# A change to a kernel

A Trainium2 kernel in Tile. Each change is traced through the code before it is run; then its result is given, and at the end why.

## The inputs

From the reference program:

~~~python
D_MODEL = 1024
BATCH = 1
SEQ = 1024
DEPTH = 2
CTX_LEN = 256
GRID_W = 64
EPS = 1e-6
N_MOD = 6
HEAD_DIM = 64
ATTN_WIDTH = D_MODEL // 2
N_HEADS = ATTN_WIDTH // HEAD_DIM
N_KV_HEADS = 2
Q_PER_KV = N_HEADS // N_KV_HEADS
ROPE_THETA = 10000.0
ATTN_BLOCK = 128
SSD_WIDTH = D_MODEL - ATTN_WIDTH
SSD_HEAD_DIM = 64
SSD_HEADS = SSD_WIDTH // SSD_HEAD_DIM
SSD_GROUPS = 2
HEADS_PER_GROUP = SSD_HEADS // SSD_GROUPS
D_STATE = 128
CONV_WIDTH = 5
SSD_CHUNK = 128
D_FF = -(-8 * D_MODEL // (3 * 256)) * 256
Q_DIM = N_HEADS * HEAD_DIM
KV_DIM = N_KV_HEADS * HEAD_DIM
BC_DIM = SSD_GROUPS * D_STATE
XBC_DIM = SSD_WIDTH + 2 * BC_DIM
IN_DIM = Q_DIM + 2 * KV_DIM + SSD_WIDTH + XBC_DIM + SSD_HEADS
IN_SPLITS = (Q_DIM, Q_DIM + KV_DIM, Q_DIM + 2 * KV_DIM, Q_DIM + 2 * KV_DIM + SSD_WIDTH,
             Q_DIM + 2 * KV_DIM + SSD_WIDTH + XBC_DIM)
kernel_name = 'hybrid_attn_ssd_dit_trunk'
_drawn_inputs = setup_inputs
def setup_inputs(seed: int = 0) -> dict:
    key = jax.random.key(seed)
    ks = jax.random.split(key, 24)
    f32 = jnp.float32
    L = DEPTH
    def nrm(k, shape, scale):
        return jax.random.normal(k, shape, f32) * scale
    def gain(k, shape):
        return 1.0 + 0.05 * jax.random.normal(k, shape, f32)
    dt0 = jnp.exp(jax.random.uniform(ks[14], (L, 2, SSD_HEADS), f32, math.log(1e-3), math.log(1e-1)))
    dt_bias = dt0 + jnp.log(-jnp.expm1(-dt0))
    a_log = jnp.log(jax.random.uniform(ks[15], (L, 2, SSD_HEADS), f32, 1.0, 16.0))
    nk = jax.random.split(ks[6], 4)
    return {
        'x': nrm(ks[0], (BATCH, SEQ, D_MODEL), 1.0),
        'c': nrm(ks[1], (BATCH, D_MODEL), 1.0),
        'ctx': nrm(ks[2], (BATCH, CTX_LEN, D_MODEL), 1.0),
        'c_ctx': nrm(ks[3], (D_MODEL,), 1.0),
        'w_mod': nrm(ks[4], (L, D_MODEL, N_MOD * D_MODEL), 0.5 * D_MODEL ** -0.5),
        'b_mod': nrm(ks[5], (L, N_MOD * D_MODEL), 0.02),
        'norm_mix_pre': gain(nk[0], (L, D_MODEL)),
        'norm_mix_post': gain(nk[1], (L, D_MODEL)),
        'norm_ffn_pre': gain(nk[2], (L, D_MODEL)),
        'norm_ffn_post': gain(nk[3], (L, D_MODEL)),
        'w_in': nrm(ks[10], (L, D_MODEL, IN_DIM), D_MODEL ** -0.5),
        'q_norm': gain(ks[11], (L, HEAD_DIM)),
        'k_norm': gain(ks[12], (L, HEAD_DIM)),
        'conv_w': nrm(ks[13], (L, CONV_WIDTH, XBC_DIM), CONV_WIDTH ** -0.5),
        'conv_b': nrm(ks[16], (L, XBC_DIM), 0.02),
        'dt_bias_fwd': dt_bias[:, 0],
        'dt_bias_bwd': dt_bias[:, 1],
        'a_log_fwd': a_log[:, 0],
        'a_log_bwd': a_log[:, 1],
        'd_skip': 1.0 + 0.1 * jax.random.normal(ks[17], (L, SSD_HEADS), f32),
        'ssd_norm': gain(ks[18], (L, SSD_WIDTH)),
        'w_out': nrm(ks[19], (L, D_MODEL, D_MODEL), D_MODEL ** -0.5),
        'w_gate': nrm(ks[20], (L, D_MODEL, D_FF), D_MODEL ** -0.5),
        'w_up': nrm(ks[21], (L, D_MODEL, D_FF), D_MODEL ** -0.5),
        'w_down': nrm(ks[22], (L, D_FF, D_MODEL), D_FF ** -0.5),
    }
def setup_inputs(seed=0):
    import zlib
    import numpy as np
    out = dict(_drawn_inputs(seed))
    spreads = {}
    factors = {'ctx': 5.034,
     'norm_ffn_post': 2.768,
     'q_norm': 8.0,
     'k_norm': 8.0,
     'conv_b': 5.386,
     'd_skip': 3.893,
     'ssd_norm': 2.801}
    for name, (base, spread) in spreads.items():
        noise = np.random.default_rng([zlib.crc32(name.encode()), seed]).standard_normal(out[name].shape)
        drawn = base * np.exp(spread * noise) if base else spread * noise
        out[name] = jnp.asarray(drawn.astype(out[name].dtype))
    for name, factor in factors.items():
        out[name] = (out[name] * factor).astype(out[name].dtype)
    return out
~~~

## The kernel

This version passes the check below. Parts that the changes do not touch are left out, as marked.

~~~python
import itertools
from contextlib import ExitStack
import numpy as np
import concourse.bass as bass
import concourse.bacc as bacc
import concourse.tile as tile
from concourse import mybir
F32 = mybir.dt.float32
F32R = mybir.dt.float32r
AF = mybir.ActivationFunctionType
ALU = mybir.AluOpType
AX = mybir.AxisListType
PSUM = bass.MemoryType.PSUM
DRAM = bass.MemoryType.DRAM
P = 128
D = 1024
KT = D // P
CTX = 256
LAT = 1024
TOK = CTX + LAT
NT = TOK // P
NCT = CTX // P
DEPTH = 2
NH = 8
HD = 64
DFF = 2816
NFF = DFF // P
EPS = 1e-6
ROWW = CTX + LAT + 6
XW = D
# ... lines 31 to 47 left out
class Trunk:
    def __init__(self, nc, tc, es, I, out):
        self.nc, self.tc, self.es, self.I, self.out = nc, tc, es, I, out
        pool = lambda name, **kw: es.enter_context(tc.tile_pool(name=name, reuse_waits="tile", **kw))
# ... lines 52 to 58 left out
        self.psm = es.enter_context(tc.tile_pool(name="psm", bufs=1, space=PSUM, reuse_waits="tile"))
        self.grp = pool("grow", bufs=1)
        self.dr = es.enter_context(tc.tile_pool(name="dr", bufs=1, space=DRAM))
        c = self.cst.tile([P, 6 * P + 2 * NT], F32, name="cst_all")
# ... lines 63 to 65 left out
        self.pick = self.cst.tile([64, 2 * NT], F32R, name="pick")
        nc.vector.tensor_copy(self.pick, c[0:64, 6 * P:6 * P + 2 * NT])
        ir = self.cst.tile([P, P], F32R, name="ident_r")
        nc.vector.tensor_copy(ir, self.ident)
        self.ident_r = ir
        self.junk = self.cst.tile([P, 512], F32, name="junk")
        self.mhalf = self.cst.tile([P, 16], F32, name="mhalf")
        nc.gpsimd.memset(self.mhalf, -0.5)
        d = lambda name, shape: self.dr.tile(shape, F32, name=name)
        self.mod_d = [d(f"mod{l}", [2, 6 * D]) for l in range(DEPTH)]
        self.x_d = [d(f"xs{i}", [TOK, D]) for i in range(2 * DEPTH)]
# ... lines 77 to 79 left out
        self.k_d = [d(f"k{l}", [P, 2, TOK]) for l in range(DEPTH)]
        self.v_d = [d(f"v{l}", [NT, P, 256]) for l in range(DEPTH)]
        self.ea_d = [d(f"ea{l}", [2, NT, 8, P]) for l in range(DEPTH)]
        self.h_d = [d(f"hs{l}", [NT, P, 2, 512]) for l in range(DEPTH)]
        self.mix_d = [d(f"mix{l}", [NT, P, 1024]) for l in range(DEPTH)]
        self.cols = {}
    def psw(self):
        return self.psm.tile([P, 512], F32, tag="w", bufs=5, name="ps_w")
    def pss(self):
        return self.psm.tile([P, 512], F32, tag="s", bufs=3, name="ps_s")
    def x(self, dt=F32, n=D):
        t = self.xp.tile([P, XW], F32, tag="x", name="xt")
        return t[:, :n] if dt is F32 else t[:, :n].bitcast(dt)
    def s2(self, dt=F32, n=512):
        t = self.s2p.tile([P, 512], F32, tag="s2", name="s2t")
        return t[:, :n] if dt is F32 else t[:, :n].bitcast(dt)
    def split(self, hi, lo, src, eng=None):
        self.nc.scalar.copy(hi, src)
        (eng or self.nc.vector).tensor_tensor(lo, src, hi.bitcast(F32), op=ALU.subtract)
    RING = 5
    def unit(self, parts, shape, dst=None, eng=None):
        nc = self.nc
        n = int(np.prod(shape))
        r = self.raw.tile([P, 1024], F32, tag="raw", name="raw_t")
        rv = r[:, :n].rearrange("p (a b) -> p a b", a=shape[0])
        for sl, ap in parts:
            nc.sync.dma_start(rv[:, :, sl], ap)
        w = dst if dst is not None else self.wr.tile([P, 2, 1024], F32R, tag="w", name="w_t")
        self.split(w[:, 0, :n], w[:, 1, :n], r[:, :n], eng)
        return w[:, :, :n].rearrange("p s (a b) -> p s a b", a=shape[0])
    def plan(self):
        I = self.I
        seq = []
        kp = lambda w, a, b: w[:, a:b].rearrange("(k p) n -> p k n", p=P)
        def chunk(l, name, c0, n, extra=None):
            w = I["w_in"][l]
            for i in range(KT // 2):
                rows = w[i * 2 * P:(i + 1) * 2 * P]
                parts = [(slice(0, n), kp(rows, c0, c0 + n))]
                m = n
                if extra:
                    parts.append((slice(n, n + extra[1]), kp(rows, extra[0], extra[0] + extra[1])))
                    m = n + extra[1]
                seq.append(((l, name, i), parts, (2, m)))
        for l in range(DEPTH):
            for ct in range(8):
                c0 = 1280 + ct * P
                seq.append(((l, "xbc", ct), [(slice(0, P), kp(I["w_in"][l], c0, c0 + P))], (KT, P)))
            chunk(l, "kv", 512, 256, (2304, 8))
            chunk(l, "q", 0, 512)
            chunk(l, "z", 768, 512)
            for kt in range(self.RING):
                seq.append(((l, "o", kt), [(slice(0, 1024), I["w_out"][l][kt * P:(kt + 1) * P, :].unsqueeze(1))], (1, 1024)))
            for grp in range(2 if l == 0 else 1):
                order = [("g", 0), ("u", 0), ("d", 0)]
                for ff in range(1, NFF):
                    order += [("g", ff), ("u", ff), ("d", ff)]
                for kind, ff in order:
                    if kind == "d":
                        seq.append(((l, kind, grp, ff), [(slice(0, 1024), I["w_down"][l][ff * P:(ff + 1) * P, :].unsqueeze(1))], (1, 1024)))
                    else:
                        w = I["w_gate" if kind == "g" else "w_up"][l]
                        seq.append(((l, kind, grp, ff), [(slice(0, P), kp(w, ff * P, (ff + 1) * P))], (KT, P)))
        self.seq, self.nemit, self.freed, self.U = seq, 0, set(), {}
    def pump(self):
        while self.nemit < len(self.seq):
            i = self.nemit
            if i >= self.RING and self.seq[i - self.RING][0] not in self.freed:
                return
            key, parts, shape = self.seq[i]
            self.U[key] = self.unit(parts, shape, None, None if key[1] in "zo" else self.nc.gpsimd)
            self.nemit += 1
    def free(self, *key):
        self.freed.add(key)
        del self.U[key]
        self.pump()
    def mm3(self, out, st, mv, first, last):
        mm = self.nc.tensor.matmul
        mm(out, st[0], mv[0], start=first, stop=False)
        mm(out, st[0], mv[1], start=False, stop=False)
        mm(out, st[1], mv[0], start=False, stop=last)
    def rstd(self, ss, n, w=1):
        nc = self.nc
        r = self.sm.tile([P, 16], F32, tag="rstd", name="rstd_t")[:, :w]
        nc.gpsimd.tensor_scalar(r, ss, 1.0 / n, EPS, op0=ALU.mult, op1=ALU.add)
        nc.gpsimd.tensor_tensor(r, r, self.mhalf[:, :w], op=ALU.pow)
        return r
    def row_rstd(self, parts, n):
        nc = self.nc
        ss = self.sm.tile([P, 4], F32, tag="ss", name="ss_t")
        for i, a in enumerate(parts):
            nc.scalar.activation(self.junk[:, :a.shape[-1]], a, AF.Square, accum_out=ss[:, i:i + 1])
        if len(parts) == 2:
            nc.gpsimd.tensor_tensor(ss[:, 2:3], ss[:, 0:1], ss[:, 1:2], op=ALU.add)
            return self.rstd(ss[:, 2:3], n)
        return self.rstd(ss[:, 0:1], n)
    def silu_c(self):
        nc = self.nc
        ps = self.psw
        c16 = self.cst.tile([16, P], F32, name="c16")
        nc.sync.dma_start(c16[0:8], self.I["c"].rearrange("o (k p) -> (o k) p", p=P))
        nc.sync.dma_start(c16[8:16], self.I["c_ctx"].rearrange("(k p) -> k p", p=P))
        nc.scalar.activation(c16, c16, AF.Silu)
        t = ps()
        nc.tensor.transpose(t[:, 0:16], c16, self.ident[:16, :16])
        self.cT = self.cst.tile([P, KT, 32], F32, name="cT")
        nc.vector.memset(self.cT, 0.0)
        nc.vector.tensor_copy(self.cT[:, :, 0:2], t[:, 0:16].rearrange("p (v k) -> p k v", v=2))
    def mod_section(self, l, sec, tiles, ps):
        nc = self.nc
        acc = ps()
        for kt in range(KT):
            r = tiles(kt)
            for j in range(4):
                nc.tensor.matmul(acc[32 * j:32 * j + 32, 0:256], self.cT[:, kt, :], r[:, j * 256:(j + 1) * 256], start=kt == 0,
                                 stop=kt == KT - 1, tile_position=(0, 32 * j))
            if kt < KT - 1:
                yield
        bm = self.s2(n=256)
        nc.gpsimd.memset(bm, 0.0)
        for j in range(4):
            c0 = sec * D + j * 256
            nc.sync.dma_start(bm[32 * j:32 * j + 2], self.I["b_mod"][l:l + 1, c0:c0 + 256].broadcast_to([2, 256]))
        nc.vector.tensor_tensor(bm, bm, acc[:, 0:256], op=ALU.add)
        for j in range(4):
            nc.sync.dma_start(self.mod_d[l][:, sec * D + j * 256:sec * D + (j + 1) * 256], bm[32 * j:32 * j + 2])
        yield
    def mod_src(self, l, sec, kt):
        return self.I["w_mod"][l, kt * P:(kt + 1) * P, sec * D:(sec + 1) * D]
    def mod_stream(self, l, secs, ps):
        for sec in secs:
            def tiles(kt):
                r = self.raw.tile([P, 1024], F32, tag="raw", name="raw_m")
                self.nc.sync.dma_start(r, self.mod_src(l, sec, kt))
                return r
            yield from self.mod_section(l, sec, tiles, ps)
    def mod_first(self):
        st = {}
        for sec, tag in ((0, "hb"), (1, "ha")):
            st[sec] = self.big.tile([P, KT, 1024], F32, tag=tag, name="mod_st")
            for kt in range(KT):
                self.nc.sync.dma_start(st[sec][:, kt], self.mod_src(0, sec, kt))
        for sec in range(2):
            for _ in self.mod_section(0, sec, lambda kt: st[sec][:, kt], self.psw):
                pass
    def mod_cols(self, l, which):
        nc = self.nc
        ps = self.psw
        s0 = 3 * which
        rows = self.s2(n=P)
# ... lines 230 to 237 left out
        cc = self.cst.tile([P, 40], F32, name=f"cols{l}{which}")
# ... lines 239 to 243 left out
    def pre_scale(self, xs):
        for a in xs:
            r = self.row_rstd([a[:, 0:512], a[:, 512:1024]], D)
            self.nc.gpsimd.tensor_scalar(a, a, r, 1.0, op0=ALU.mult, op1=ALU.mult)
    def pre_flip(self, xs, span, i, l, which):
        nc = self.nc
        ps = self.psw
        cc = self.cols[l, which]
        n = len(xs) * P
# ... lines 253 to 255 left out
        dst = self.hT[nm]
        for k2 in range(0, KT, 2):
            t = ps()
            h = self.s2()
            for k in range(2):
                kt = k2 + k
                for j, a in enumerate(xs):
                    nc.tensor.transpose(t[:, k * n + j * P:k * n + (j + 1) * P], a[:, kt * P:(kt + 1) * P], self.ident)
            for k in range(2):
                kt = k2 + k
                nc.scalar.activation(h[:, k * n:(k + 1) * n], t[:, k * n:(k + 1) * n], AF.Identity,
                                     bias=cc[:, 8 * v + kt:8 * v + kt + 1], scale=cc[:, 16 + 8 * v + kt:17 + 8 * v + kt])
            hv = h[:, 0:2 * n].rearrange("p (k n) -> p k n", k=2)
            hi = dst[:, k2:k2 + 2, 0, col0:col0 + n]
            nc.gpsimd.tensor_scalar(hi, hv, 1.0, 1.0, op0=ALU.mult, op1=ALU.mult)
            nc.vector.tensor_tensor(dst[:, k2:k2 + 2, 1, col0:col0 + n], hv, hi.bitcast(F32), op=ALU.subtract)
    def x_src(self, i, t):
        if i < 0:
            return self.I["ctx"][0, t * P:(t + 1) * P, :] if t < NCT else self.I["x"][0, (t - NCT) * P:(t - NCT + 1) * P, :]
        return self.x_d[i][t * P:(t + 1) * P, :]
    def hT_alloc(self, which):
        n = CTX if which == "hc" else 512
        return self.big.tile([P, KT, 2, n], F32R, tag=which, name=which)
    def hslice(self, t):
        if t < 2:
            return self.hT["hc"], t * P
        if t < 6:
            return self.hT["ha"], (t - 2) * P
        return self.hT["hb"], (t - 6) * P
    SPANS = (("hc", 0, 256), ("ha", 256, 512), ("hb", 768, 512))
    def w_tok(self, l, name, m, tiles, proc, filler=None):
        tail = None
        for t in tiles:
            h, o = self.hslice(t)
            p = self.pss()
            for kt in range(KT):
                u = self.U[l, name, kt // 2]
                self.mm3(p[:, :m], (h[:, kt, 0, o:o + P], h[:, kt, 1, o:o + P]), (u[:, 0, kt % 2], u[:, 1, kt % 2]),
                         kt == 0, kt == KT - 1)
                if t == tiles[-1] and kt % 2:
                    self.free(l, name, kt // 2)
            nxt = proc(t, p)
# ... lines 298 to 304 left out
    def xbc(self, l, filler=None, before=()):
        nc, tc = self.nc, self.tc
        ps = self.psw
        cw = self.cst.tile([P, 8, 6], F32, name=f"convw{l}")
        rows = self.s2(n=P)
# ... lines 310 to 314 left out
        def rowbuf():
            row = self.convp.tile([P, ROWW], F32, tag="row", name="row")
            nc.gpsimd.memset(row[:, 0:2], 0.0)
            nc.gpsimd.memset(row[:, 258:260], 0.0)
            nc.gpsimd.memset(row[:, ROWW - 2:ROWW], 0.0)
            return row
        def mm(ct, row, span):
            nm, t0, n = span
            h = self.hT[nm]
            u = self.U[l, "xbc", ct]
            p = self.pss()
            for kt in range(KT):
                self.mm3(p[:, :n], (u[:, 0, kt], u[:, 1, kt]), (h[:, kt, 0, :], h[:, kt, 1, :]), kt == 0, kt == KT - 1)
            o = 2 if nm == "hc" else t0 + 4
            nc.scalar.copy(row[:, o:o + n], p[:, :n])
        def conv_part(ct, row, o0, n):
            acc = self.x(n=n)
            nc.scalar.activation(acc, row[:, o0 + 2:o0 + 2 + n], AF.Identity, bias=cw[:, ct, 5:6], scale=cw[:, ct, 2:3])
            for k in (0, 1, 3, 4):
                nc.vector.scalar_tensor_tensor(acc, row[:, o0 + k:o0 + k + n], cw[:, ct, k:k + 1], acc, op0=ALU.mult, op1=ALU.add)
            nc.scalar.activation(acc, acc, AF.Silu)
            runs = [(0, 0, CTX), (258, CTX, 512)] if o0 == 0 else [(0, o0 - 2, n)]
            for at, t0, m in runs:
                if ct >= 4:
                    nc.scalar.dma_start(self.bc_d[l][ct - 4, :, t0:t0 + m], acc[:, at:at + m])
                if ct < 6:
                    p = ps()
                    for j in range(0, m, P):
                        nc.tensor.transpose(p[:, j:j + P], acc[:, at + j:at + j + P], self.ident)
                    o = self.s2(n=m)
                    nc.scalar.copy(o, p[:, :m])
                    nc.scalar.dma_start(self.xtok_d[l][t0:t0 + m, ct * P:(ct + 1) * P].rearrange("(t p) n -> p t n", p=P),
                                        o.rearrange("p (t n) -> p t n", n=P))
        def conv(ct, row, ctx):
            conv_part(ct, row, *((0, 770) if ctx else (258, 512)))
            conv_part(ct, row, 770, 512)
        with tc.tile_pool(name=f"conv{l}", bufs=4, reuse_waits="tile") as self.convp:
            rows = [rowbuf() for ct in range(4)]
            before = dict(before)
            for span in self.SPANS:
                for f in before.get(span, ()):
                    f()
                for ct in range(4):
                    mm(ct, rows[ct], span)
                    if span is self.SPANS[-1]:
                        self.free(l, "xbc", ct)
            for ct in range(4, 8):
                conv(ct - 4, rows[ct - 4], True)
                rows.append(rowbuf())
                for span in self.SPANS:
                    if ct < 6 or l == 0 or span[0] != "hc":
                        mm(ct, rows[ct], span)
                    if filler:
                        filler()
                self.free(l, "xbc", ct)
            for ct in range(4, 8):
                conv(ct, rows[ct], ct < 6 or l == 0)
    def rope_tab(self, tab, wname, l):
        nc = self.nc
        tv = tab.rearrange("p (t n) -> p t n", n=2 * HD)
        nc.sync.dma_start(tv, self.I["rope"].rearrange("(t p) n -> p t n", p=P))
        nc.gpsimd.tensor_tensor(tv, tv, self.qkw[l, wname].unsqueeze(1).broadcast_to([P, NT - NCT, 2 * HD]), op=ALU.mult)
        return tv
    def qk(self, l, t, p, nh, wname, tab, qn, b):
# ... lines 379 to 383 left out
        ss = self.sm.tile([P, 8], F32, tag="ss8", name="ss8")[:, :nh]
# ... lines 385 to 401 left out
    def kv_proc(self, l, t, p, tab):
# ... lines 403 to 413 left out
        def tail():
            pt = self.psw()
            for g in range(2):
                nc.tensor.transpose(pt[:, g * P:(g + 1) * P].bitcast(F32R), ks[:, g].rearrange("p c d -> p (c d)"), self.ident_r)
            ko = xk[:, 512:768]
            nc.scalar.copy(ko, pt[:, 0:256])
            nc.scalar.dma_start(self.k_d[l][:, :, t * P:(t + 1) * P], ko.bitcast(F32).rearrange("p (g n) -> p g n", g=2))
        return tail
    def q_proc(self, l, t, p, tab):
# ... lines 423 to 426 left out
        def tail():
            o = self.x(F32R)
            for g in range(2):
                pt = self.psw()
                for h in range(4):
                    nc.tensor.transpose(pt[:, h * P:(h + 1) * P].bitcast(F32R), st[:, 4 * g + h].rearrange("p c d -> p (c d)"), self.ident_r)
                nc.scalar.copy(o[:, g * 512:(g + 1) * 512], pt)
            nc.scalar.dma_start(self.q_d[l][t], o.bitcast(F32))
        return tail
    def load_qkw(self, l):
        nc = self.nc
        self.qkw = getattr(self, "qkw", {})
        for nm in ("q_norm", "k_norm"):
            w = self.cst.tile([P, 2 * HD], F32, tag=nm, name=f"{nm}{l}")
            a = self.I[nm][l:l + 1, :]
            nc.sync.dma_start(w[:, 0:64], a.broadcast_to([P, 64]))
            nc.sync.dma_start(w[:, 64:96], a[:, 32:64].broadcast_to([P, 32]))
            nc.sync.dma_start(w[:, 96:128], a[:, 0:32].broadcast_to([P, 32]))
            self.qkw[l, nm] = w
    def ssd_prep(self, l, kv):
        nc = self.nc
        ps = self.psw
        n = NT * 8
        bias = self.sm.tile([P, 16], F32, tag="dtb", bufs=2, name="dtbias")
        A = self.sm.tile([P, 16], F32, tag="dtA", bufs=2, name="dtA")
        self.dsk = kv.tile([P, 8], F32, name="dsk")
# ... lines 453 to 458 left out
        dt = self.dt = kv.tile([P, 2, NT, 8], F32, name="dt")
        dtf = dt[:].rearrange("p d t h -> p (d t h)")
        bb = lambda a, d: a[:, 8 * d:8 * d + 8].unsqueeze(1).broadcast_to([P, NT, 8])
        v4 = lambda a: a.rearrange("p (d t h) -> p d t h", d=2, h=8)
        for d in range(2):
            nc.vector.tensor_tensor(dt[:, d], self.dt_raw[:], bb(bias, d), op=ALU.add)
        nc.vector.scalar_tensor_tensor(u, dtf, -1.0, dtf, op0=ALU.mult, op1=ALU.max)
        nc.scalar.activation(u, u, AF.Exp, scale=-1.0)
        nc.vector.tensor_scalar(v, u, 2.0, None, op0=ALU.add)
        nc.vector.reciprocal(v, v)
        nc.vector.tensor_tensor(u, u, v, op=ALU.mult)
        nc.vector.tensor_tensor(v, u, u, op=ALU.mult)
        nc.vector.tensor_scalar(w, v, 1.0 / 17.0, 1.0 / 15.0, op0=ALU.mult, op1=ALU.add)
        for m in (13.0, 11.0, 9.0, 7.0, 5.0, 3.0, 1.0):
            nc.vector.tensor_tensor(w, w, v, op=ALU.mult)
            nc.vector.tensor_scalar(w, w, 1.0 / m, None, op0=ALU.add)
        nc.vector.scalar_tensor_tensor(w, u, 2.0, w, op0=ALU.mult, op1=ALU.mult)
        nc.vector.scalar_tensor_tensor(dtf, dtf, 0.0, w, op0=ALU.max, op1=ALU.add)
        for d in range(2):
            nc.vector.scalar_tensor_tensor(v4(u)[:, d], dt[:, d], -1.0, bb(A, d), op0=ALU.mult, op1=ALU.mult)
        ex = self.ex = kv.tile([P, 3, 2, NT, 8], F32, name="ex")
# ... lines 480 to 496 left out
        nc.gpsimd.memset(er[0:64], 0.0)
        nc.sync.dma_start(er[0:2 * NT], self.ea_d[l].rearrange("d t h p -> (d t) (h p)"))
        self.eaT = kv.tile([64, 1024], F32R, name="eaT")
        nc.scalar.copy(self.eaT, er[0:64])
        nc.vector.tensor_tensor(self.eaT[32:32 + 2 * NT], er[0:2 * NT], self.eaT[0:2 * NT].bitcast(F32), op=ALU.subtract)
    ORDER = (tuple(range(NT)), (1, 0) + tuple(range(NT - 1, 1, -1)))
    def ssd_states(self, l):
        nc = self.nc
        hb8 = lambda a: a.unsqueeze(2).broadcast_to([P, 8, HD])
        v8 = lambda a: a.rearrange("p (h d) -> p h d", d=HD)
        need = lambda c: l == 0 or c >= NCT
        H = [None, None]
        zero = self.s2()
        nc.gpsimd.memset(zero, 0.0)
        for d in range(2):
            c0 = self.ORDER[d][0]
            if need(c0):
                nc.scalar.dma_start(self.h_d[l][c0, :, d], zero)
        for k in range(NT - 1):
            for d in range(2):
                c, cn = self.ORDER[d][k], self.ORDER[d][k + 1]
                xb = self.x(n=768)
                nc.sync.dma_start(xb, self.xtok_d[l][c * P:(c + 1) * P, :])
                nc.vector.tensor_tensor(v8(xb[:, 0:512]), v8(xb[:, 0:512]), hb8(self.ex[:, 1, d, c]), op=ALU.mult)
                p = self.psw()
                for g in range(2):
                    nc.tensor.matmul(p[:, g * 256:(g + 1) * 256], xb[:, 512 + g * P:512 + (g + 1) * P], xb[:, g * 256:(g + 1) * 256],
                                     start=True, stop=True)
                nxt = self.s2()
                if H[d] is None:
                    nc.scalar.copy(nxt, p)
                else:
                    nc.gpsimd.tensor_tensor(v8(nxt), v8(H[d]), hb8(self.ex[:, 2, d, c]), op=ALU.mult)
                    nc.vector.tensor_tensor(nxt, nxt, p, op=ALU.add)
                H[d] = nxt
                if need(cn):
                    nc.scalar.dma_start(self.h_d[l][cn, :, d], nxt)
            yield
    def ssd(self, l, lp):
        nc = self.nc
        hb8 = lambda a: a.unsqueeze(2).broadcast_to([P, 8, HD])
        v8 = lambda a: a.rearrange("p (h d) -> p h d", d=HD)
        nrm = self.grp.tile([P, D], F32, tag="grow", name="ssd_nrm")[:, 0:512]
        nc.sync.dma_start(nrm, self.I["ssd_norm"][l:l + 1, :].broadcast_to([P, 512]))
        def decays(c):
            L = [lp.tile([P, 1024], F32, tag="L", bufs=4, name="ssd_L") for d in range(2)]
            for d in range(2):
                nc.gpsimd.affine_select(L[d].rearrange("p (h n) -> p h n", h=8), self.dt[:, d, c].unsqueeze(2).broadcast_to([P, 8, P]),
                                        pattern=[[0, 8], [1, P]], compare_op=ALU.is_equal, fill=0.0, base=0, channel_multiplier=-1)
                i = d * NT + c
                for h in range(2):
                    ea = self.pss()
# ... lines 549 to 555 left out
        def chunk(c, W):
# ... lines 557 to 561 left out
            nc.sync.dma_start(hin, self.h_d[l][c])
            pg = self.psw()
            for g in range(2):
                nc.tensor.matmul(pg[:, g * P:(g + 1) * P], bc[:, g], bc[:, 2 + g], start=True, stop=True)
            pi = [self.psw(), self.psw()]
            for d in range(2):
                for g in range(2):
                    nc.tensor.matmul(pi[d][:, g * 256:(g + 1) * 256], bc[:, 2 + g], hin[:, d, g * 256:(g + 1) * 256], start=True, stop=True)
            v4 = lambda a: a.rearrange("p (g h n) -> p g h n", g=2, h=4)
            nc.vector.tensor_tensor(v4(W), v4(W), pg[:, 0:256].rearrange("p (g n) -> p g n", g=2).unsqueeze(2).broadcast_to([P, 2, 4, P]),
                                    op=ALU.mult)
            py = self.psw()
            for h in range(8):
                nc.tensor.matmul(py[:, h * HD:(h + 1) * HD], W[:, h * P:(h + 1) * P], xt[:, h * HD:(h + 1) * HD], start=True, stop=True)
# ... lines 576 to 579 left out
        def finish(c, py, y, y2, xt):
# ... lines 581 to 587 left out
            nc.vector.scalar_tensor_tensor(y, y, r, nrm, op0=ALU.mult, op1=ALU.mult)
            pt = self.psw()
            for k in range(4):
                nc.tensor.transpose(pt[:, k * P:(k + 1) * P], y[:, k * P:(k + 1) * P], self.ident)
            m = self.x(F32R).rearrange("p (k s n) -> p k s n", k=4, s=2)
            self.split(m[:, :, 0], m[:, :, 1], pt.rearrange("p (k n) -> p k n", k=4))
            nc.scalar.dma_start(self.mix_d[l][c].rearrange("p (k s n) -> p k s n", k=4, s=2), m.bitcast(F32))
        cs = list(range(0 if l == 0 else NCT, NT))
        zs, mid = {}, {}
        def gate(t, p):
            zs[t] = self.s2()
            nc.scalar.activation(zs[t], p, AF.Silu)
        Ws = {cs[0]: decays(cs[0])}
        def steps():
            for i in range(len(cs) + 1):
                if i + 1 < len(cs):
                    Ws[cs[i + 1]] = decays(cs[i + 1])
                if i < len(cs):
                    mid[i] = chunk(cs[i], Ws.pop(cs[i]))
                if i:
                    finish(cs[i - 1], *mid.pop(i - 1))
                yield
        return gate, steps()
    def gate_row(self, l, sec, wname, v):
        nc = self.nc
        g = self.grp.tile([P, D], F32, tag="grow", name="gate_row")
        w = self.x()
        nc.sync.dma_start(g, self.mod_d[l][v:v + 1, sec * D:(sec + 1) * D].broadcast_to([P, D]))
        nc.sync.dma_start(w, self.I[wname][l:l + 1, :].broadcast_to([P, D]))
        nc.gpsimd.tensor_tensor(g, g, w, op=ALU.mult)
        return g
    def postnorm(self, halves, acc, t, grow, src, dst, pool_add=False):
        nc = self.nc
        r = self.row_rstd(halves, D)
        xt = self.x()
        nc.sync.dma_start(xt, self.x_src(src, t))
        for i in range(2):
            s = slice(i * 512, (i + 1) * 512)
            nc.vector.scalar_tensor_tensor(acc[:, s], halves[i], r, grow[:, s], op0=ALU.mult, op1=ALU.mult)
        (nc.gpsimd if pool_add else nc.vector).tensor_tensor(xt, xt, acc, op=ALU.add)
        nc.scalar.dma_start(dst, xt)
        return xt
    def attention(self, l, atp, filler=None, early=None):
        nc = self.nc
        ha = self.big.tile([P, 8192], F32, tag="ha", name="att_a")
        hb = self.big.tile([P, 8192], F32R, tag="hb", name="att_b")
        hc = self.big.tile([P, 4096], F32R, tag="hc", name="att_c")
        pbuf = [ha[:, i * TOK:(i + 1) * TOK] for i in range(6)]
        kst = hc[:, 0:2 * TOK].rearrange("p (g n) -> p g n", g=2)
        vst = atp.tile([P, NT, 2, P], F32R, name="vst")
        nc.gpsimd.dma_start(kst, self.k_d[l])
        nc.gpsimd.dma_start(vst.rearrange("p t g n -> p t (g n)"), self.v_d[l].rearrange("t p n -> p t n"))
        ptb = [hc[:, 3072:4096]] + [atp.tile([P, 1024], F32R, name=f"att_pt{i}") for i in range(2)]
        ptb = [a.rearrange("p (s n) -> p s n", s=2) for a in ptb]
        mxa = [hb[:, 6144 + i * 1024:7168 + i * 1024].rearrange("p (k s n) -> p k s n", k=4, s=2) for i in range(2)]
        count = {"p": 0, "t": 0}
        w = self.I["w_out"][l]
        wo = [self.U[l, "o", kt] for kt in range(self.RING)]
        for kt in range(self.RING, KT):
            i = kt - self.RING
            dst = hb[:, i * 2048:(i + 1) * 2048].rearrange("p (s n) -> p s n", s=2)
            wo.append(self.unit([(slice(0, 1024), w[kt * P:(kt + 1) * P, :].unsqueeze(1))], (1, 1024), dst))
        tiles = list(range(0 if l == 0 else NCT, NT))
        units = [(t, g, hp) for t in tiles for g in range(2) for hp in range(2)]
        qs, prs, lat = {}, {}, {}
        def load_q(t):
            qs[t] = []
            for c in range(2):
                q = self.x(F32R).rearrange("p (h n) -> p h n", h=NH)
                src = self.q_d[l][t, 64 * c:64 * c + 64].rearrange("p (h n) -> p h n", h=NH)
                for r in range(2):
                    nc.gpsimd.dma_start(q[64 * r:64 * r + 64], src)
                qs[t].append(q)
        def scores(u):
            t, g, hp = u
            nk = (NCT if t < NCT else NT) * P
            if t not in qs:
                load_q(t)
            pr = []
            for h in range(2):
                hd = 4 * g + 2 * hp + h
                pb = pbuf[count["p"] % 6][:, :nk]
                count["p"] += 1
                st = self.sm.tile([P, 8], F32, tag="att", bufs=12, name="att_st")
                n = 0
                for j in range(0, nk, 512):
                    m = min(512, nk - j)
                    s = self.pss()
                    for c in range(2):
                        nc.tensor.matmul(s[:, :m], qs[t][c][:, hd], kst[:, g, j:j + m], start=c == 0, stop=c == 1)
                    nc.vector.tensor_scalar(pb[:, j:j + m], s[:, :m], -0.125, None, op0=ALU.mult, op1=ALU.min, accum_out=st[:, n:n + 1])
                    n += 1
                nmx = st[:, 0:1]
                if n > 1:
                    nmx = st[:, 3:4]
                    nc.vector.tensor_reduce(nmx, st[:, 0:n], axis=AX.X, op=ALU.min)
                nc.scalar.activation(pb, pb, AF.Exp, bias=nmx, scale=-1.0, accum_out=st[:, 4:5])
                nc.vector.reciprocal(st[:, 5:6], st[:, 4:5])
                nc.gpsimd.tensor_scalar(pb, pb, st[:, 5:6], 1.0, op0=ALU.mult, op1=ALU.mult)
                pr.append(pb)
            prs[u] = pr
        def values(u):
            t, g, hp = u
            nk = NCT if t < NCT else NT
            pr = prs.pop(u)
            av = self.psw()[:, 0:256]
            for k2 in range(0, nk, 2):
                tp = self.psw()
                for k in range(2):
                    for h in range(2):
                        nc.tensor.transpose(tp[:, (2 * k + h) * P:(2 * k + h + 1) * P], pr[h][:, (k2 + k) * P:(k2 + k + 1) * P], self.ident)
                pt = ptb[count["t"] % 3]
                count["t"] += 1
                self.split(pt[:, 0], pt[:, 1], tp)
                for k in range(2):
                    for c in range(2):
                        kt = k2 + k
                        nc.tensor.matmul(av, vst[:, kt, g], pt[:, c, k * 256:(k + 1) * 256], start=kt == 0 and c == 0,
                                         stop=kt == nk - 1 and c == 1)
            lo = self.s2(n=256)
            nc.scalar.copy(lo[0:64], av[64:128])
            o = self.s2(n=P)
            for r in range(2):
                nc.vector.tensor_tensor(o[64 * r:64 * r + 64], av[0:64, r * P:(r + 1) * P], lo[0:64, r * P:(r + 1) * P], op=ALU.add)
            ma = mxa[t % 2]
            self.split(ma[:, 2 * g + hp, 0], ma[:, 2 * g + hp, 1], o)
        grow = {}
        def oproj(t):
            v = 1 if t < NCT else 0
            if v not in grow:
                grow[v] = self.gate_row(l, 2, "norm_mix_post", v)
            ms = self.x(F32R).rearrange("p (k s n) -> p k s n", k=4, s=2)
            nc.gpsimd.dma_start(ms, self.mix_d[l][t].rearrange("p (k s n) -> p k s n", k=4, s=2))
            halves = [self.psw(), self.psw()]
            one = lambda n, kt: self.mm3(halves[n], *([(a[:, 0], a[:, 1]) for a in (
                mxa[t % 2][:, kt] if kt < 4 else ms[:, kt - 4], wo[kt][:, :, 0, n * 512:(n + 1) * 512])]), kt == 0, kt == KT - 1)
            if t == tiles[-1]:
                for kt in range(KT):
                    for n in range(2):
                        one(n, kt)
                    if kt < self.RING:
                        self.free(l, "o", kt)
            else:
                for n in range(2):
                    for kt in range(KT):
                        one(n, kt)
            self.postnorm(halves, self.x(), t, grow[v], 2 * l - 1, self.x_d[2 * l][t * P:(t + 1) * P, :])
        scores(units[0])
        for i, u in enumerate(units):
            if i + 1 < len(units):
                scores(units[i + 1])
            if early and i == len(units) - 1:
                early(0)
            values(u)
            if filler:
                filler()
            if i % 4 == 3 and i > 3:
                oproj(tiles[i // 4 - 1])
        if early:
            early(1)
        oproj(tiles[-1])
        if early:
            early(2)
    def pre_load(self, span, i, src):
        t = span[1] // P + 2 * i
        xs = [self.x(), self.x()]
        for j in range(2):
            self.nc.sync.dma_start(xs[j], self.x_src(src, t + j))
        return xs
    def pre_pair(self, span, i, src, l, which):
        xs = self.pre_load(span, i, src)
        self.pre_scale(xs)
        return lambda: self.pre_flip(xs, span, i, l, which)
    def ffn(self, l, grp, spans, acc, filler=None, done=None, hook=None):
        nc = self.nc
        hid = {}
        LAST = NFF - 2
        def gateup(ff, hook=None):
            us = {kind: self.U[l, kind, grp, ff] for kind in "gu"}
            for i, (nm, t0, n) in enumerate(spans):
                if i and hook:
                    hook()
                h = self.hT[nm]
                ps = {}
                for kind in "gu":
                    u = us[kind]
                    p = ps[kind] = self.psw()
                    for kt in range(KT):
                        self.mm3(p[:, :n], (u[:, 0, kt], u[:, 1, kt]), (h[:, kt, 0, :], h[:, kt, 1, :]), kt == 0, kt == KT - 1)
                    if i == len(spans) - 1:
                        self.free(l, kind, grp, ff)
                s = self.s2(n=n)
                nc.scalar.activation(s, ps["g"][:, :n], AF.Silu)
                nc.vector.tensor_tensor(s, s, ps["u"][:, :n], op=ALU.mult)
                hd = self.x(F32R, n=2 * n).rearrange("p (s n) -> p s n", s=2)
                self.split(hd[:, 0], hd[:, 1], s)
                hid[ff, nm] = hd
        def down(ffs):
            us = [self.U[l, "d", grp, ff] for ff in ffs]
            for nm, t0, n in spans:
                hds = [hid.pop((ff, nm)) for ff in ffs]
                for o in range(0, n, P):
                    t = (t0 + o) // P
                    for c in range(2):
                        s = slice(c * 512, (c + 1) * 512)
                        p = self.pss()
                        for i, (u, hd) in enumerate(zip(us, hds)):
                            self.mm3(p, (hd[:, 0, o:o + P], hd[:, 1, o:o + P]), (u[:, 0, 0, s], u[:, 1, 0, s]), i == 0, i == len(ffs) - 1)
                        if ffs[0] == 0:
                            nc.scalar.copy(acc[t][:, s], p)
                        else:
                            nc.vector.tensor_tensor(acc[t][:, s], acc[t][:, s], p, op=ALU.add)
                    if done and ffs[0] == LAST:
                        done(t)
            for ff in ffs:
                self.free(l, "d", grp, ff)
        fill = (lambda: next(filler, None)) if filler else lambda: None
        gateup(0, hook)
        fill()
# ... lines 807 to 812 left out
        down([LAST, LAST + 1])
    def finish(self, l, t, acc, pool_add=False):
        v = 1 if t < NCT else 0
        if self.fgrow[0] != (l, v):
            self.fgrow = ((l, v), self.gate_row(l, 5, "norm_ffn_post", v))
        a = acc[t]
        dst = self.x_d[1][t * P:(t + 1) * P, :] if l == 0 else self.out[0, (t - NCT) * P:(t - NCT + 1) * P, :]
        return self.postnorm([a[:, 0:512], a[:, 512:1024]], a, t, self.fgrow[1], 2 * l, dst, pool_add)
def emit(nc, tc, I, out, dump=None):
    with ExitStack() as es:
        k = Trunk(nc, tc, es, I, out)
        k.hT, k.fgrow = {}, (None, None)
        k.plan()
        SC, SA, SB = k.SPANS
        tiles = list(range(NT))
        step = lambda g: lambda *a: next(g, None)
        k.silu_c()
        k.mod_first()
# ... lines 831 to 835 left out
        k.pre_pair(SA, 1, -1, 0, 0)()
        late = {SB: [lambda i=i: k.pre_pair(SB, i, -1, 0, 0)() for i in range(2)]}
        def drain(*gs):
            for g in gs:
                for _ in g:
                    pass
        for l in range(DEPTH):
            ms = k.mod_stream(0, (2, 3, 4), k.psw) if l == 0 else iter(())
            k.load_qkw(l)
            k.xbc(l, step(ms), late)
            with tc.tile_pool(name=f"kv{l}", bufs=1, reuse_waits="tile") as kv:
                k.dt_raw = k.cst.tile([P, NT, 8], F32, tag="dt_raw", name="dt_raw")
                qt = tiles if l == 0 else tiles[NCT:]
                tab = k.rope_tab(k.x(), "k_norm", l)
                k.w_tok(l, "kv", 264, tiles, lambda t, p: k.kv_proc(l, t, p, tab), step(ms))
                k.ssd_prep(l, kv)
                tabq = k.rope_tab(kv.tile([P, 1024], F32, tag="L", bufs=4, name="rope_q"), "q_norm", l)
                st = k.ssd_states(l)
                k.w_tok(l, "q", 512, qt, lambda t, p: k.q_proc(l, t, p, tabq), lambda: (next(ms, None), next(st, None)))
                drain(ms, st)
                gate, ss = k.ssd(l, kv)
                k.w_tok(l, "z", 512, qt, gate, step(ss))
                drain(ss)
                k.mod_cols(l, 1)
            with tc.tile_pool(name=f"att{l}", bufs=1, reuse_waits="tile") as atp:
                fl = {}
                def early(stage):
                    if stage == 0:
                        fl[0] = k.pre_pair(SC if l == 0 else SA, 0, 2 * l, l, 1)
                    elif stage == 1:
                        if l == 0:
                            drain(m1)
                            k.mod_cols(1, 0)
                        fl[0]()
                        fl[1] = k.pre_pair(SA, l, 2 * l, l, 1)
                    else:
                        fl[1]()
                if l == 0:
                    m1 = itertools.chain(k.mod_stream(0, (5,), k.pss), k.mod_stream(1, range(6), k.pss))
                    k.attention(l, atp, lambda: (next(m1, None), next(m1, None)), early)
                else:
                    k.attention(l, atp, None, early)
            if dump and dump(k, l):
                return
            with tc.tile_pool(name=f"acc{l}", bufs=1, reuse_waits="tile") as accp:
                A = lambda t, tag, n: accp.tile([P, D], F32, tag=tag, bufs=n, name="ffn_acc")
                if l == 0:
                    acc = {t: A(t, "acc", 6) for t in range(6)}
                    def fill_a():
                        for i in range(2):
                            for _ in range(5):
                                yield
                            f = k.pre_pair(SB, i, 0, 0, 1)
                            yield
                            f()
                    k.ffn(0, 0, (SC, SA), acc, fill_a(), hook=lambda: k.pre_pair(SA, 1, 0, 0, 1)())
                    accb = {}
                    def fill_b():
                        pairs = ((SC, 0), (SA, 0), (SA, 1))
                        xs = {}
                        for n, (span, i) in enumerate(pairs):
                            t = span[1] // P + 2 * i
                            xs[n] = [k.finish(0, t + j, acc) for j in range(2)]
                            if n == 1:
                                accb.update({t: A(t, "acc", 6) for t in range(6, 10)})
                            yield
                            if n:
                                k.pre_flip(xs.pop(n - 1), *pairs[n - 1], 1, 0)
                            k.pre_scale(xs[n])
                        yield
                        k.pre_flip(xs.pop(2), *pairs[2], 1, 0)
                    ys = {}
                    def done_b(t):
                        ys[t] = k.finish(0, t, accb)
                        if t % 2:
                            k.pre_scale([ys[t - 1], ys[t]])
                    k.ffn(0, 1, (SB,), accb, fill_b(), done_b)
                    late = {SB: [lambda i=i: k.pre_flip([ys[6 + 2 * i], ys[7 + 2 * i]], SB, i, 1, 0) for i in range(2)]}
                else:
                    hc = k.big.tile([P, 4096], F32, tag="hc", name="acc_c")
                    acc = {t: hc[:, (t - 2) * D:(t - 1) * D] if t < 6 else A(t, "acc", 4) for t in range(NCT, NT)}
                    sb = [k.pre_pair(SB, 0, 2, 1, 1)]
                    def hook():
                        sb[0]()
                        k.pre_pair(SB, 1, 2, 1, 1)()
                    k.ffn(1, 0, (SA, SB), acc, None, lambda t: k.finish(1, t, acc, t % 2 == 1), hook)
NAMES = ["x", "c", "ctx", "c_ctx", "w_mod", "b_mod", "norm_mix_pre", "norm_mix_post", "norm_ffn_pre", "norm_ffn_post",
         "w_in", "q_norm", "k_norm", "conv_w", "conv_b", "dt_bias_fwd", "dt_bias_bwd", "a_log_fwd", "a_log_bwd", "d_skip",
         "ssd_norm", "w_out", "w_gate", "w_up", "w_down"]
def kernel(**inputs):
# ... lines 926 to 932 left out
    for name, a in arrays.items():
        I[name[3:]] = nc.dram_tensor(name, a.shape, mybir.dt.from_np(a.dtype), kind="ExternalInput").ap()
    out = nc.dram_tensor("out_x", (1, LAT, D), F32, kind="ExternalOutput").ap()
# ... lines 936 to 940 left out
~~~

## The check

Each version is built for the chip and then run in the instruction-level simulator with its race detector on. The run must end, and the outputs must be finite and agree with the reference within bounds. A version can fail by a data race, a semaphore race, a deadlock, NaN or inf, wrong values, a read of memory that it has not written, or a refusal by the build. The simulator fills memory that was never written with NaN and refuses most reads of bytes that still belong to an earlier tile. Tile gives a tile its slot at its first write; tiles of one tag take their slots in the order in which the code first writes them, while other ready work may be reordered; a deadlock over slots is found when the kernel is built.

## Change 1, to the kernel above

~~~diff
--- before.py
+++ after.py
@@ -686,12 +686,14 @@
                 nc.gpsimd.tensor_scalar(pb, pb, st[:, 5:6], 1.0, op0=ALU.mult, op1=ALU.mult)
                 pr.append(pb)
             prs[u] = pr
-        def values(u):
+        def values(u, op):
             t, g, hp = u
             nk = NCT if t < NCT else NT
             pr = prs.pop(u)
             av = self.psw()[:, 0:256]
             for k2 in range(0, nk, 2):
+                if k2 in (2, 6) and nk == NT:
+                    next(op, None)
                 tp = self.psw()
                 for k in range(2):
                     for h in range(2):
@@ -718,34 +720,50 @@
                 grow[v] = self.gate_row(l, 2, "norm_mix_post", v)
             ms = self.x(F32R).rearrange("p (k s n) -> p k s n", k=4, s=2)
             nc.gpsimd.dma_start(ms, self.mix_d[l][t].rearrange("p (k s n) -> p k s n", k=4, s=2))
-            halves = [self.psw(), self.psw()]
-            one = lambda n, kt: self.mm3(halves[n], *([(a[:, 0], a[:, 1]) for a in (
-                mxa[t % 2][:, kt] if kt < 4 else ms[:, kt - 4], wo[kt][:, :, 0, n * 512:(n + 1) * 512])]), kt == 0, kt == KT - 1)
+            acc = self.x()
+            def one(p, n, kt):
+                m = mxa[t % 2][:, kt] if kt < 4 else ms[:, kt - 4]
+                u = wo[kt][:, :, 0, n * 512:(n + 1) * 512]
+                self.mm3(p, (m[:, 0], m[:, 1]), (u[:, 0], u[:, 1]), kt == 0, kt == KT - 1)
+            def post(halves):
+                self.postnorm(halves, acc, t, grow[v], 2 * l - 1, self.x_d[2 * l][t * P:(t + 1) * P, :])
             if t == tiles[-1]:
+                halves = [self.psw(), self.psw()]
                 for kt in range(KT):
                     for n in range(2):
-                        one(n, kt)
+                        one(halves[n], n, kt)
                     if kt < self.RING:
                         self.free(l, "o", kt)
-            else:
-                for n in range(2):
-                    for kt in range(KT):
-                        one(n, kt)
-            self.postnorm(halves, self.x(), t, grow[v], 2 * l - 1, self.x_d[2 * l][t * P:(t + 1) * P, :])
+                post(halves)
+                return
+            halves = []
+            for n in range(2):
+                p = self.psw()
+                for kt in range(KT):
+                    one(p, n, kt)
+                    if kt % 2 == 1:
+                        if kt == KT - 1:
+                            halves.append(acc[:, n * 512:(n + 1) * 512])
+                            nc.scalar.copy(halves[n], p)
+                            if n:
+                                post(halves)
+                        yield
         scores(units[0])
+        op = iter(())
         for i, u in enumerate(units):
             if i + 1 < len(units):
                 scores(units[i + 1])
             if early and i == len(units) - 1:
                 early(0)
-            values(u)
+            if i % 4 == 0 and i:
+                op = oproj(tiles[i // 4 - 1])
+            values(u, op)
             if filler:
                 filler()
-            if i % 4 == 3 and i > 3:
-                oproj(tiles[i // 4 - 1])
         if early:
             early(1)
-        oproj(tiles[-1])
+        for _ in oproj(tiles[-1]):
+            pass
         if early:
             early(2)
     def pre_load(self, span, i, src):
~~~

### Trace

1. The diff, in order.
 - `values(u, op)` gains `if k2 in (2, 6) and nk == NT: next(op, None)` before each such `tp` (PSUM tag "w").
 - `oproj` becomes a generator. `acc = self.x()` (tag "x") is named earlier, and `one` takes the PSUM tile as an argument.
 - The last-tile branch keeps two halves, calls `post`, then returns.
 - The other branch uses one PSUM tile `p` per half, copies it into `acc[:, n*512:(n+1)*512]`, and yields after each odd `kt`.
 - The driver makes `op = oproj(tiles[i // 4 - 1])` at `i % 4 == 0 and i`, drops the old call at `i % 4 == 3 and i > 3`, and drains the last tile with a `for`.
 - Memory involved: `mxa`, `ms`, `wo`, `grow`, `x_d[2 * l]`.

2. Does the number of resumptions match the number of yields for a latent tile? The generator yields at kt = 1, 3, 5, 7 for n = 0 and again for n = 1, so 8 yields. `post(halves)` runs before the eighth. A unit with nk = 10 runs k2 = 0, 2, 4, 6, 8 and resumes at 2 and 6. Four units give 8 resumptions, which reach `post`. The counts agree exactly for layer 1, where `tiles` is 2..9: i = 4 makes oproj(2), and tile 3's units drive it to the end. The last such case is i = 28..31, tile 9's units driving oproj(8).

3. Is `mxa` overwritten while it is being read? oproj(t-1) reads `mxa[(t-1) % 2]`, while tile t's `self.split(ma[...])` writes `mxa[t % 2]`. At t = 5 these are index 0 and index 1. Tile t+1 writes index 0 only after oproj(t-1) was emitted in full, and Tile tracks that write-after-read. No overlap within the pair.

4. Can the long-lived `p` starve tag "w" (5 slots)? At a resumption `av` and `p` are open, and one or two `tp` tiles are in flight: at most four are needed. The filler uses `k.pss` during attention, so its accumulator takes a slot of tag "s". Could `p` block a strictly rotating allocator, since it lives over two units? Slots come from a free pool: the existing `acc = ps()` of `mod_section` on tag "s" lives over several yields while `scores` takes more tag "s" tiles than there are slots, so holding one tile does not hold up the others. Interleaved matmul groups of `av`, `tp` and `p` lie in different banks; the Trainium skill's PSUM page confines the clearing by a group's first matmul to the bank containing its output, so none clears another's bits. This closes.

5. Does tag "x" need more tiles at once? In the new code, just before `post` on a middle tile, `ms`, `acc` and two `q` tiles of the next tile are live, and `xt` follows: five. In the last round the two `pre_load` tiles of `early(0)` stand beside `ms`, `acc` and `xt`: again five. The old last round held the same two, `ms`, `acc` and `xt`. The pool's slot count is among the left-out lines of `__init__`; the demand seen here does not rise above the old one.

6. Are the new operands legal and written? `nc.scalar.copy(halves[n], p)` reads PSUM fp32 and writes SBUF fp32 on ScalarE, which is allowed. `acc[:, 0:512]` is written at n = 0 and `acc[:, 512:1024]` at n = 1 before `row_rstd` reads both. In `postnorm`, `acc[:, s]` and `halves[i]` are then the same bytes at identical offsets, an elementwise in-place update; `finish` in the printed code has the same form. The Square reads are ordered before the overwrite by tracked dependencies. No missing element.

7. Does `grow` (bufs=1) survive lazy execution? The body of `oproj` starts at its first resumption. For layer 0, `grow[1]` is made for a context tile and `grow[0]` when oproj(2) starts at i = 12, after oproj(1) finished at i = 11. The old row's readers all precede the new write.

8. What happens for layer 0's context tiles? `tiles` is 0..9, and units i = 0..3 belong to tile 0 with an empty `op`. At i = 4, `op = oproj(tiles[0])`. Units i = 4..7 belong to t = 1, where `nk = NCT if t < NCT else NT` gives 2. `range(0, 2, 2)` yields only k2 = 0, and `nk == NT` is false as well. Resumptions: 0 of the 8 needed. At i = 8, `op = oproj(tiles[1])` replaces the generator, with nothing draining the old one.

9. Is tile 0 projected elsewhere? The only `for _ in oproj(...)` takes `tiles[-1]`, which is 9. The removed line had called oproj(0) at i = 7. Tile 1's generator is driven by t = 2 at i = 8..11 and is complete. Hence only tile 0 loses its `postnorm`, the writer of `x_d[0][0:128]`.

10. Are those rows read? At the last unit, i = 39, `early(0)` calls `k.pre_pair(SC, 0, 2 * l, l, 1)` with l = 0. `pre_load` computes t = 0 and issues `dma_start(xs[0], self.x_src(0, 0))`, and `x_src` returns `self.x_d[0][0:128, :]`. `x_d[0]` is its own DRAM tile `xs0`, with rows 128 upward written by the other tiles; the printed code has no other writer of rows 0..127. The load therefore takes never-written DRAM on every schedule. `pre_scale` squares it, and the FFN's `finish` reads the same rows again. The context stream feeds layer 1's keys and values, so the damage would also reach the output.

11. Weighing: slots, banks, shapes and the latent tiles' counts hold. The certain fault is the dropped oproj(0) in layer 0. What it meets first is the load of `x_d[0][0:128]`, bytes with no writer and filled with NaN by the simulator. The forecast is a read of never-written memory; a report worded as NaN on the way is the nearest alternative.

Verdict before the run: it reads memory that it has not written, or goes out of bounds (chance of passing: 3 in 100).

### Result

The version produced NaN or inf.

~~~text
NonfiniteError: xs0_95 has 131072 nan elements, 100%
~~~

## Trying a fix

Steps 8 to 10 found this fault: `op` for tile 0 is replaced at i = 8 unresumed. The message's `xs0` is `x_d[0]`, and 131072 elements are its unwritten 128 rows of 1024. The repair must finish any generator before `op` is replaced.

~~~diff
--- before.py
+++ after.py
@@ -757,4 +757,6 @@
                 early(0)
             if i % 4 == 0 and i:
+                for _ in op:
+                    pass
                 op = oproj(tiles[i // 4 - 1])
             values(u, op)
~~~

At i = 8 the loop emits all of `oproj(0)`, before tile 2 writes `mxa[0]` and before `early(0)` loads the rows. Later generators have reached `post` and only end. The drain adds `ms`, `acc` and `xt` beside the two `q` tiles of tile 2, five as elsewhere, and one open `p`. `grow[1]` is made then and serves tile 1. A left-out slot count is the small remaining risk. Chance of passing: 92 in 100.

The patched version passed the check.

The pass confirms that tile 0's missing projection was the fault. It also shows that the early `acc` and the long-lived `p` fit, though the slot count of tag "x" stays unseen. The patch cures the fault. It gives up interleaving for tile 0 alone, whose projection runs whole at i = 8. Another way was to resume `op` in the units with `nk < NT` too; each of them has only `k2` = 0, so it would have to resume twice there to reach the 8 yields. The patched version was not run on a chip.

## Why change 1 failed

The deciding rule comes from the code: a generator body runs only when it is resumed, so replacing a generator that was never resumed drops all its work. Before the change, `oproj(tiles[i // 4 - 1])` was a plain call at `i % 4 == 3 and i > 3`, which issued the whole projection whatever `nk` was.

A chip would be harmed too (not run): the update of tile 0 is missing, and later code reads whatever the DRAM holds.

The trace in hindsight. The cause was right, but the outcome put first was not: step 11 forecast "a read of never-written memory", while the run reported NaN, its stated alternative. Steps 8 to 10 decided it.

Step 3 is false as a general claim: "Tile t+1 writes index 0 only after oproj(t-1) was emitted in full". For t = 1, tile 2 writes index 0 although none of oproj(0) was emitted; step 8 supplies the true count.

Step 5 could not see the left-out slot count of tag "x" and compared only the demand with the old one, and step 4 inferred the allocator's behaviour from `mod_section`. The patched version keeps the same long-lived `p` and early `acc` and passed, which supports both closings.

To carry over. When a call becomes a generator resumed inside another loop, count resumptions against yields for every kind of iteration, including the shortest trip count. Where they can fall short, drain the generator before it is replaced.
